# A change to a kernel

A Trainium2 kernel in raw Bass. Each change is traced through the code before it is run; then its result is given, and at the end why.

## The inputs

From the reference program:

~~~python
D_MODEL = 2048
BATCH = 1
SEQ = 512
DEPTH = 1
D_MIX = D_MODEL
WIDTH_A = D_MIX // 2
WIDTH_B = D_MIX - WIDTH_A
CHUNK = 128
HEADS_A = 8
DH_A = WIDTH_A // HEADS_A
HEADS_B = 16
DH_B = WIDTH_B // HEADS_B
Q_BLOCK = 128
EPS = 1e-6
SPLIT_SIZES = (WIDTH_A, WIDTH_A, WIDTH_A, WIDTH_B, WIDTH_B, WIDTH_B, WIDTH_B, HEADS_B)
D_IN = sum(SPLIT_SIZES)
DEPTH_2 = 2
GRID_W = 64
CTX_LEN = 256
GLA_HEADS = 4
GLA_DK = 256
GLA_DV = 256
GLA_KEY_W = GLA_HEADS * GLA_DK
GLA_VAL_W = GLA_HEADS * GLA_DV
GLA_GATE_RANK = 16
GLA_TAU = 16.0
GLA_CHUNK = 64
CONV_W = D_MODEL // 2
CONV_K = 3
POOL_W = D_MODEL
POOL_WINDOWS = (2, 4, 8, 16)
POOL_GROUP = POOL_W // len(POOL_WINDOWS)
E_SIZES = (GLA_KEY_W, GLA_VAL_W, GLA_GATE_RANK, GLA_GATE_RANK, GLA_KEY_W, GLA_VAL_W,
           CONV_W, CONV_W, CONV_W, CONV_W)
E_IN = sum(E_SIZES)
E_STATE_COLS = GLA_KEY_W + GLA_VAL_W + 2 * GLA_GATE_RANK
E_MIX = GLA_VAL_W + CONV_W
O_IN = 2 * POOL_W
LN_EPS = 1e-5
_drawn_inputs = setup_inputs
def setup_inputs(seed=0):
    out = dict(first_inputs(seed))
    for name, value in second_inputs(seed + 1).items():
        if name != "x":
            out[name + "_2"] = value
    return out
def setup_inputs(seed=0):
    import zlib
    import numpy as np
    out = dict(_drawn_inputs(seed))
    spreads = {}
    factors = {'b_ada': 4.917,
     'ln_v_b': 8.0,
     'ctx_2': 8.0,
     'c_ctx_2': 8.0,
     'b_ada_2': 6.424,
     'w_gate_f_2': 8.0,
     'b_gate_f_2': 8.0,
     'w_gate_b_2': 8.0,
     'b_gate_b_2': 8.0,
     'gla_norm_w_2': 47.913,
     'pool_scale_2': 46.305}
    for name, (base, spread) in spreads.items():
        noise = np.random.default_rng([zlib.crc32(name.encode()), seed]).standard_normal(out[name].shape)
        drawn = base * np.exp(spread * noise) if base else spread * noise
        out[name] = jnp.asarray(drawn.astype(out[name].dtype))
    for name, factor in factors.items():
        out[name] = (out[name] * factor).astype(out[name].dtype)
    return out
~~~

## The kernel

This version passes the check below. Parts that the changes do not touch are left out, as marked.

~~~python
import numpy as np
import concourse.bass as bass
from concourse import mybir
P = 128
D = 2048
S = 512
SC = 256
KT = D // P
GC = 512
NT = S // P
NTC = SC // P
EPS, LN_EPS = 1e-6, 1e-5
ALPHA = float(np.float32(4.0 ** 0.25))
TAU = 16.0
HEADS_A, HEADS_B, DH_B = 8, 16, 64
# ... lines 16 to 22 left out
def plan():
    g = []
    def add(name, w, col, n, mode, operand, kt=KT, tile0=0, tok=S, width=GC):
# ... lines 26 to 56 left out
    kc = 0
# ... lines 58 to 62 left out
    hosts = [("f", 0), ("q", 0), ("q", 1), ("k", 0), ("k", 1), ("v", 0), ("v", 1), ("gb", 0), ("gb", 1),
             ("wo1", 0), ("wo1", 1), ("wo1", 2), ("wo1", 3), ("ck", 1), ("cv", 0), ("ek", 1), ("eq", 0), ("eq", 1),
             ("ev", 0), ("ev", 1), ("egb", 1), ("wo2", 0), ("wo2", 1), ("wo2", 2), ("wo2", 3),
             ("xp", 1), ("xp", 2), ("xp", 3)]
    for x in g:
        if (x["name"], x["i"]) in hosts:
            x["part"] = 8 + hosts.index((x["name"], x["i"]))
    return g, first, total
GROUPS, FIRST, CHUNKS = plan()
DVE_EVAC = ("wo1", "wo2", "wo3", "xp", "pool")
N_START = 8
VEC = {}
# ... lines 75 to 82 left out
T_CROSS, T_TAKEN, T_OUT = 5, 1, 2
T_HEAD = T_ENTER + T_LOGIT + T_DIAGONAL
assert T_HEAD + sum(T_LEVEL) + T_CROSS + T_TAKEN + T_OUT == 2 * KT
assert KT in [T_HEAD + sum(T_LEVEL[:n + 1]) for n in range(len(LEVELS))]
# ... lines 87 to 92 stand in the diff
def k_tile(g, t):
    return WO2_TILES[t] if g["name"] == "wo2" else g["tile0"] + t
def split_behind(n, t):
    g = GROUPS[n]
# ... lines 97 to 109 left out
def early(n):
    if n and GROUPS[n - 1]["operand"] == GROUPS[n]["operand"] or GROUPS[n]["name"] in ("cr", "pool"):
# ... lines 112 to 120 left out
TMP = 0
AT_X_TOK, AT_START, AT_WS_RAW = 0, 8192, 16384
AT_RSTD_X, AT_PARK = 6144, 6656
START_RING, SLABS, SLAB = 6, 4, 4
# ... lines 125 to 129 left out
AT_CTOK, AT_KC, AT_VC, AT_RC, AT_WGC = 8704, 8704, 10752, 12800, 13056
# ... lines 131 to 138 left out
class Build:
    def __init__(self, nc, A, out):
# ... lines 141 to 144 left out
        self.op_hi = sb("op_hi", [P, KT, S], f32r)
        self.op_lo = sb("op_lo", [P, KT, S], f32r)
# ... lines 147 to 155 left out
        self.mod = sb("mod", [P, 144 + 32])
# ... lines 157 to 160 left out
        self.ps = nc.alloc_psum_tensor("ps", [P, 8, GC], f32)
# ... lines 162 to 170 left out
        self.c_sp = nc.dram_tensor("conv_spill", (P, 2 * GLA_HEADS, 4 * S), f32, kind="Internal").ap()
        self.sems = {}
        self.bank_free = [self.sem("even_banks_free"), self.sem("odd_banks_free")]
# ... lines 174 to 177 left out
    def at(self, word, *shape):
        n = 1
        for k in shape:
            n *= k
        assert word + n <= ARENA, (word, shape)
        v = self.arena[:, word:word + n]
        if len(shape) == 2:
            v = v.rearrange("p (a b) -> p a b", a=shape[0])
        if len(shape) == 3:
            v = v.rearrange("p (a b c) -> p a b c", a=shape[0], b=shape[1])
        return v
    def sem(self, name):
        if name not in self.sems:
            self.sems[name] = self.nc.alloc_semaphore(name)
        return self.sems[name]
    def weight(self, g):
        name, _, part = g["w"].partition(".")
# ... lines 195 to 204 left out
def ordinal(n):
    return sum(x["part"] is not None for x in GROUPS[:n])
# ... lines 207 to 211 left out
def sync_program(B, sp):
    A, sem, at = B.A, B.sem, B.at
# ... lines 214 to 234 left out
            sp.wait_ge(sem("part_tile"), 2 * (m - START_RING) + 2)
# ... lines 236 to 247 left out
        first = k_tile(g, 2 * m) - g["tile0"]
# ... lines 249 to 251 left out
    def modulation(n, m):
        part, o = GROUPS[n]["part"], ordinal(n)
# ... lines 254 to 261 left out
            sp.wait_ge(sem("part_tile"), KT * o + 2 * m - 2)
# ... lines 263 to 265 left out
        before = n and GROUPS[n - 1]["part"] is not None
# ... lines 267 to 321 left out
    def beside_store(k, i):
        sp.wait_ge(sem("beside_left"), i * 8 + (4 * k + 8))
        rows = B.c_sp[:, 2 * i + k, :] if isinstance(i, int) else \
            B.c_sp[:, bass.ds(i * 2 + k, 1), :].rearrange("p o w -> p (o w)")
        sp.dma_start(rows, B.a_raw[:, :, :, :].rearrange("p a b c -> p (a b c)")).then_inc(sem("beside_stored"), 16)
    def head_turn(i):
        g = GROUPS[FIRST["beside"]]
        for m in range(KT):
# ... lines 330 to 332 left out
            cols = slice(col, col + GC) if isinstance(i, int) else bass.ds(i * 2 * GC + col, GC)
# ... lines 334 to 367 left out
    for n, name in enumerate(names):
# ... lines 369 to 386 left out
        if name == "f":
            sp.wait_ge(sem("op_tile"), KT)
            sp.wait_ge(sem("va_used"), 4 * SLABS)
            for r, v in enumerate(("ln_v_g", "ln_v_b")):
                sp.dma_start(at(TMP, 2, 1024)[:, r, :], A[v].to_broadcast([P, 1024])).then_inc(sem("ln_rows_in"), 16)
        if name == "q" and g["i"] == 0:
            sp.wait_ge(sem("f_summed"), 1)
            sp.dma_start(B.f_sp, B.arena[96:112, AT_F:AT_F + S]).then_inc(sem("f_spilled"), 16)
            sp.wait_ge(sem("f_spilled"), 16)
            for b in range(NT):
                sp.dma_start(at(AT_FQ, NT, HEADS_B)[:, b, :],
# ... lines 398 to 404 stand in the diff
            gate_weights(B, sp, at(AT_WGC, 2, 1024), slice(0, 1024), sem("ctx_gates_in"))
    for j in range(4):
        sp.wait_ge(sem("out_rows"), j + 1)
        cols = slice(j * GC, (j + 1) * GC)
        sp.dma_start(B.out[0].rearrange("(t p) d -> p t d", p=P)[:, :, cols], at(AT_OUT, NT, D)[:, :, cols])\
            .then_inc(sem("out_done"), 16)
    sp.wait_ge(sem("out_done"), 64)
def gate_weights(B, sp, dst, cols, signal):
    for d, (w, b) in enumerate((("w_gate_f_2", "b_gate_f_2"), ("w_gate_b_2", "b_gate_b_2"))):
        sp.dma_start(dst[16 * d:16 * d + 16, d, :], B.A[w][0][:, cols]).then_inc(signal, 16)
        sp.dma_start(dst[32:33, d, :], B.A[b][0:1, cols]).then_inc(signal, 16)
N_ROW_LOADS = 12
LAG = 3
def pool_program(B, pool):
    nc, sem, at = B.nc, B.sem, B.at
# ... lines 420 to 427 left out
    n = FIRST["wo1"]
    pool.wait_ge(B.bank_free[n % 2], n // 2 + 1)
# ... lines 430 to 440 left out
def row_loads(B, act):
    A, sem = B.A, B.sem
    rows = B.Y[:, 15, :].rearrange("p (r c) -> p r c", c=P)
    loads = 0
    def vector(name, src):
        nonlocal loads
        k, n = VEC[name], src.shape[0]
        while n:
            r, q = divmod(k, P)
            m = min(n, P - q)
            act.dma_start(rows[q:q + m, r, :], src[0:m, :]).then_inc(sem("rows_in"), 16)
# ... lines 452 to 469 left out
def scalar_program(B, act):
    nc, sem, at, ps, Y = B.nc, B.sem, B.at, B.ps, B.Y
    ACT = mybir.ActivationFunctionType
    f32 = mybir.dt.float32
    Act = nc.scalar.activation
    def high_tile(c, width):
# ... lines 476 to 478 left out
        if c >= RING:
            act.wait_ge(sem("w_used"), c - RING + 1)
        Act(B.w_hi[:, c % RING, 0:width], B.w_raw[:, raw, c % 2, 0:width], ACT.Copy).then_inc(sem("hi_done"), 1)
    def step(n, t):
        c, k, width = GROUPS[n]["kc"], GROUPS[n]["kt"], GROUPS[n]["width"]
        after = GROUPS[n + 1]["width"] if n + 1 < len(GROUPS) else 0
# ... lines 485 to 488 left out
    def ahead(n):
        c, k, width = GROUPS[n]["kc"], GROUPS[n]["kt"], GROUPS[n]["width"]
        after = GROUPS[n + 1]["width"] if n + 1 < len(GROUPS) else 0
        if k == KT and after == width and not early(n) and not split_behind(n, 0) \
                and GROUPS[n]["name"] not in ("wo1", "ck", "cv", "wo2", "wo3"):
            with act.Fori(0, 2) as r:
                for t in range(c + 4, c + 12):
# ... lines 496 to 498 left out
                    act.wait_ge(sem("w_used"), r * 8 + (t - RING + 1))
                    Act(B.w_hi[:, t % RING, 0:width], B.w_raw[:, raw, t % 2, 0:width],
                        ACT.Copy).then_inc(sem("hi_done"), 1)
# ... lines 502 to 508 left out
    def split_beside(n, t):
        g = GROUPS[n]
        for operand, k in split_behind(n, t):
# ... lines 512 to 519 left out
            if g["name"] == "pool" and t == 0:
                act.wait_ge(B.bank_free[(n - 1) % 2], (n - 1) // 2 + 1)
            high_operand(k)
    def high_operand(k):
        Act(B.op_hi[:, k, :], Y[:, k, :], ACT.Copy).then_inc(sem("op_high"), 1)
# ... lines 525 to 532 left out
            high_tile(GROUPS[n]["kc"] + 4 + t, GC)
# ... lines 534 to 539 left out
    def split_hi(operand, src, tok=S, tiles=KT, ready=None):
        if operand:
            last = max(x["kc"] + x["kt"] for x in GROUPS if x["operand"] == operand - 1)
            act.wait_ge(sem("w_used"), last)
        for t in range(tiles):
# ... lines 545 to 550 stand in the diff
            return at(TMP, 4, S)[:, t % 4, 0:tok]
        split_hi(operand, src, tok)
    def norm():
        sqr = at(AT_SQ, 2, 2048)
        for j in range(4):
# ... lines 556 to 564 left out
        Act(r, r, ACT.Exp, scale=-0.5).then_inc(sem("deviation"), 1)
    def stream_squares(n, t):
        g = GROUPS[n]
        if not (g["name"] == "wo1" and g["i"] and t == 3 or g["name"] == "cr" and t == 0):
            return
        j = n - 1 - FIRST["wo1"]
        act.wait_ge(B.bank_free[(n - 1) % 2], (n - 1) // 2 + 1)
        if j:
            act.wait_ge(sem("stream_squares_added"), j)
        Act(at(AT_SQ, 2048), Y[:, 4 * j:4 * j + 4, :].rearrange("p a b -> p (a b)"),
            ACT.Square).then_inc(sem("stream_squared"), 1)
# ... lines 576 to 581 stand in the diff
            act.wait_ge(sem("variance"), 2)
            Act(at(AT_RSTD, S), at(AT_RSTD, S), ACT.Ln)
        if place == ("ck", 0, 3):
            nc.scalar.drain()
            Act(at(AT_RSTD, S), at(AT_RSTD, S), ACT.Exp, scale=-0.5).then_inc(sem("deviation"), 1)
        for d, at_tile in enumerate((5, 13)):
            if place == ("ck", 0, at_tile):
# ... lines 589 to 591 left out
            if place == ("ck", 0, at_tile + 1):
                nc.scalar.drain()
                Act(tc[:, d, :], tc[:, d, :], ACT.Exp, scale=-1.0)
            if place == ("ck", 0, at_tile + 2):
                nc.scalar.drain()
                Act(tc[:, d, :], tc[:, d, :], ACT.Ln, bias=1.0).then_inc(sem("ctx_log"), 1)
        for d, at_tile in enumerate((7, 11)):
            if place == ("ck", 1, at_tile):
                act.wait_ge(sem("ctx_sums"), d + 1)
                act.wait_ge(sem("ctx_gates"), d + 1)
                Act(pair(d, 0), context_banks(ps, 0), ACT.Exp, scale=1.0 / TAU)
                Act(pair(d, 1), context_banks(ps, 1), ACT.Exp, scale=1.0 / TAU).then_inc(sem("ctx_decays"), 1)
        if g["name"] == "cv" and not g["i"] and t in (1, 4, 7, 10):
            j = t // 3
            act.wait_ge(sem("normed"), j + 1)
            for k in range(4 * j, 4 * j + 4):
                scale = B.vec[:, VEC["final_g"] + k:VEC["final_g"] + k + 1]
# ... lines 609 to 611 left out
        if place == ("cv", 1, 9):
            act.wait_ge(sem("ctx_states"), 1)
            Act(states[:, 0:2, :], ps[:, 0:2, :], ACT.Copy)
            Act(states[:, 2:4, :], ps[:, 6:8, :], ACT.Copy).then_inc(sem("states_out"), 1)
        if place == ("ek", 0, 12):
            act.wait_ge(sem("ctx_states"), 2)
            Act(states[:, 4:8, :], ps[:, 4:8, :], ACT.Copy).then_inc(sem("states_out"), 1)
# ... lines 619 to 633 left out
    def deviation(k):
        act.wait_ge(sem("variance"), k + 3)
        r = at(AT_RSTD, S)
        Act(r, r, ACT.Ln, bias=B.eps[:, 0:1])
        nc.scalar.drain()
        Act(r, r, ACT.Exp, scale=-0.5).then_inc(sem("deviation"), 1)
# ... lines 640 to 642 left out
    def normed_operand():
        n = first_use(5)
        act.wait_ge(sem("w_used"), GROUPS[n]["kc"])
        for t in range(KT):
            act.wait_ge(sem("tile_normed"), t + 1)
            if t >= 4:
                act.wait_ge(sem("op_tile"), KT * 5 + t - 3)
# ... lines 650 to 652 left out
            Act(B.op_hi[:, t, :], x, ACT.Copy).then_inc(sem("op_high"), 1)
# ... lines 654 to 667 left out
    for t in range(KT):
        act.wait_ge(sem("turned"), t + 1)
        Act(Y[:, t, :], ps[:, 1 + t % 4, :], ACT.Copy).then_inc(sem("x_turned"), 1)
    norm()
    for slab in range(SLABS):
        for t in range(SLAB):
            k = SLAB * slab + t
            act.wait_ge(sem("modulated"), k + 1)
            Act(B.op_hi[:, k, :], slab_input(B, slab)[:, t, :], ACT.Copy).then_inc(sem("op_high"), 1)
    for c in range(4):
        high_tile(c, GROUPS[FIRST["f"]]["width"])
    for n, g in enumerate(GROUPS):
# ... lines 680 to 689 left out
        if name == "va":
            va = at(AT_VA, NT, 1024)[:, :, i * GC:(i + 1) * GC]
            if i == 0:
                act.wait_ge(sem("va_used"), 4 * (SLABS - 1) + 2)
                Act(va, ps[:, 0:4, :], ACT.Gelu).then_inc(B.bank_free[0], 1)
            else:
# ... lines 696 to 698 left out
                Act(va[:, 3, :], at(AT_PARK, S), ACT.Gelu).then_inc(B.bank_free[1], 1)
# ... lines 700 to 704 left out
        bank = 4 * (n % 2)
        free = B.bank_free[n % 2]
        if name not in DVE_EVAC:
            act.wait_ge(sem("w_used"), g["kc"] + g["kt"])
        banks = ps[:, bank:bank + 4, :]
        if name == "f":
# ... lines 711 to 713 left out
            Act(f, ps[96:112, bank, :], ACT.Identity, bias=B.bf[96:112, :]).then_inc(free, 1)
# ... lines 715 to 717 left out
            Act(f2, f2, ACT.Exp, scale=-1.0)
            nc.scalar.drain()
            Act(f2, f2, ACT.Ln, bias=1.0).then_inc(sem("f_log"), 1)
            act.wait_ge(sem("value_variance"), 1)
            Act(B.small[:, 0:4], B.small[:, 0:4], ACT.Sqrt).then_inc(sem("value_deviation"), 1)
        if name == "q":
            if i == 0:
                act.wait_ge(sem("spilled"), 16)
            Act(Y[:, 8 + 4 * i:12 + 4 * i, :], banks, ACT.Copy, scale=DH_B ** -0.5).then_inc(free, 1)
        if name == "k":
            Act(at(AT_K, 8, S)[:, 4 * i:4 * i + 4, :], banks, ACT.Copy).then_inc(free, 1)
        if name == "v":
            Act(at(AT_V, NT, 1024)[:, :, i * GC:(i + 1) * GC], banks, ACT.Copy).then_inc(free, 1)
# ... lines 731 to 734 left out
        if name in TMP_USERS:
            act.wait_ge(sem("tmp_free"), tmp_uses(n) + 1)
            Act(at(TMP, 4, S), banks, ACT.Silu).then_inc(sem("tmp_full"), 1)
            nc.scalar.drain().then_inc(free, 1)
        if name == "gb" and i == 1:
# ... lines 740 to 746 stand in the diff
            Act(at(AT_KC, NTC, 1024)[:, :, i * GC:(i + 1) * GC], ps[:, bank:bank + 2, :], ACT.Copy).then_inc(free, 1)
        if name == "cv":
            Act(at(AT_VC, NTC, 1024)[:, :, i * GC:(i + 1) * GC], ps[:, bank:bank + 2, :], ACT.Copy).then_inc(free, 1)
            if i == 1:
                from_mod(3)
        if name == "r":
            act.wait_ge(sem("gates_cleared"), 2)
            Act(B.arena[0:32, AT_RT:AT_RT + S], ps[0:32, bank, :], ACT.Copy).then_inc(free, 1)
        if name == "ek":
            act.wait_ge(sem("spilled"), 80)
            Act(Y[:, 4 * i:4 * i + 4, :], banks, ACT.Copy).then_inc(free, 1)
        if name == "eq":
            Act(Y[:, 8 + 4 * i:12 + 4 * i, :], banks, ACT.Copy, scale=DK ** -0.5).then_inc(free, 1)
        if name == "ev":
            Act(at(AT_VE, NT, 1024)[:, :, i * GC:(i + 1) * GC], banks, ACT.Copy).then_inc(free, 1)
# ... lines 762 to 792 left out
def modulated(operand):
    return MOD_OPERANDS[operand]
UNITS = NT * HEADS_B
def attention_scalar(B, act):
    nc, sem, at, ps, Y = B.nc, B.sem, B.at, B.ps, B.Y
    ACT = mybir.ActivationFunctionType
    Act = nc.scalar.activation
    logit, p_t = at(AT_LOGIT, 2, S), at(AT_PT, 2, S)
    kc = GROUPS[FIRST["ua"]]["kc"]
# ... lines 802 to 804 left out
    def high_to(tiles):
        nonlocal made
        while made < tiles:
# ... lines 808 to 810 left out
            act.wait_ge(sem("w_used"), c - RING + 1)
            Act(B.w_hi[:, c % RING, :], B.w_raw[:, c // 2 % RAW, c % 2, :], ACT.Copy).then_inc(sem("hi_done"), 1)
            made += 1
    def pair_out(q):
        act.wait_ge(sem("o_turned"), q + 3)
        Act(Y[:, 8 + q, :], ps[:, 6, :], ACT.Copy).then_inc(sem("o_taken"), 1)
    for u in range(UNITS + 1):
# ... lines 818 to 830 left out
        if u % 16 == 15:
            turn = u // 16
            act.wait_ge(sem("w_used"), kc + KT * (turn + 1))
# ... lines 834 to 844 left out
def gla_scalar(B, act):
    nc, sem, at, ps, Y = B.nc, B.sem, B.at, B.ps, B.Y
    ACT = mybir.ActivationFunctionType
    Act = nc.scalar.activation
# ... lines 849 to 852 left out
    kc = GROUPS[first]["kc"]
# ... lines 854 to 856 left out
    act.wait_ge(sem("part_tile"), KT * ordinal(first))
    with act.Fori(0, GLA_HEADS) as i:
        made = 4
        def high_to(tiles):
            nonlocal made
            while made < tiles:
# ... lines 863 to 865 left out
                act.wait_ge(sem("w_used"), i * 32 + (c - RING + 1))
                Act(B.w_hi[:, c % RING, :], B.w_raw[:, c // 2 % RAW, c % 2, :], ACT.Copy).then_inc(sem("hi_done"), 1)
                made += 1
        def leave(k):
            act.wait_ge(sem("w_used"), i * 32 + (kc + KT * (k + 1)))
            act.wait_ge(sem("beside_stored"), i * 32 + 16 * (k + 1))
            out = B.a_raw[:, :, :, :].rearrange("p a b c -> p (a b) c")
            for b in range(4):
                Act(out[:, b, :], ps[:, b, :], ACT.Copy).then_inc(sem("beside_left"), 1)
# ... lines 875 to 878 left out
        Act(M[:, 1, :, :], Y[:, bass.ds(i * 2 + 8, 2), :], ACT.Copy).then_inc(sem("head_staged"), 1)
# ... lines 880 to 883 left out
        Act(tmp, tmp, ACT.Exp, scale=-1.0)
        high_to(6)
        nc.scalar.drain()
        Act(tmp, tmp, ACT.Ln, bias=1.0).then_inc(sem("g_log"), 1)
        high_to(9)
        act.wait_ge(sem("totals"), i + 1)
        Act(B.small[:, 16:32], tot, ACT.Exp, scale=1.0 / TAU).then_inc(sem("block_decays"), 1)
        for n in range(len(LEVELS)):
            act.wait_ge(sem("distances"), i * len(LEVELS) + n + 1)
            x = level_buffer(B, n).rearrange("p w a s -> p (w a s)")
            Act(x, x, ACT.Exp, scale=1.0 / TAU).then_inc(sem("decays"), 1)
# ... lines 895 to 903 left out
        Act(tmp[:, 2:4, :], E, ACT.Exp, scale=1.0 / TAU).then_inc(sem("cross_decays"), 1)
        high_to(32)
        act.wait_ge(sem("cross_scores"), i + 1)
        for j in range(NT):
            if j:
                last = Act(am[:, j, 0:P * j], ps[:, 4 + j, 0:P * j], ACT.Copy)
            if j < NT - 1:
                last = Act(am[:, j, P * (j + 1):S], ps[:, 4 + j, P * (j + 1):S], ACT.Copy)
# ... lines 912 to 920 left out
        Act(at(AT_R, 1, S), at(AT_R, 1, S), ACT.Exp, scale=-0.5).then_inc(sem("o_deviation"), 1)
        high_to(36)
    nc.scalar.drain().then_inc(B.bank_free[(FIRST["egb"] - 1) % 2], GLA_HEADS)
    nc.scalar.drain().then_inc(B.bank_free[FIRST["egb"] % 2], GLA_HEADS)
def tensor_program(B, pe):
    nc, sem, at, ps, Y = B.nc, B.sem, B.at, B.ps, B.Y
    f32 = mybir.dt.float32
    mm = nc.tensor.matmul
    def turn(out, src, rows=P):
        return nc.tensor.transpose(out, src, B.ident[0:rows, 0:rows])
    def reduce_parts(parity, out, vectors=2):
        for v in range(vectors):
            for j in range(4):
                last = mm(out[:, 4 * v + j:4 * v + j + 1], B.acc[:, parity, v, j * P:(j + 1) * P], B.ones[:, 0:1],
# ... lines 935 to 940 stand in the diff
        hi, lo = B.w_hi[:, slot, :], B.w_lo[:, slot, :]
        if g["mode"] == "T":
            w, tok = g["width"], g["tok"]
            blocks = [(j, min(P, w - j * P)) for j in range((w + P - 1) // P)]
            for j, m in blocks:
                if left:
                    left(j)
                if j == 2 and t == 0 and g["name"] in ("wo2", "wo3") and g["i"] == 2:
                    pe.wait_ge(sem("shift_taken"), ("wo2", "wo3").index(g["name"]) + 1)
                if j == 3 and taken is not None:
# ... lines 951 to 957 stand in the diff
                          start=False, stop=last_t)
        else:
            for j in range(g["tok"] // P):
                if j == 3 and taken is not None:
# ... lines 962 to 968 stand in the diff
        return last
    def group(n, r=None):
        g = GROUPS[n]
        c = lambda v, per: v if r is None else r * per + v
        if n >= 2:
            pe.wait_ge(B.bank_free[n % 2], c(n // 2, 1))
        pending = n >= 2 and GROUPS[n - 2]["part"] is not None
        taken = c(ordinal(n - 1), 2) if pending else None
        hook = n >= 1 and GROUPS[n - 1]["part"] is not None
        if g["name"] in ("ek", "r") and n in (FIRST["ek"], FIRST["r"]):
# ... lines 979 to 985 stand in the diff
                pe.wait_ge(sem("shift_added"), ("wo2", "wo3").index(g["name"]) + 1)
                mm(ps[:, 4 * ((n + 1) % 2) + 2, :], B.ones, at(AT_SUM, S), start=True, stop=True)\
                    .then_inc(sem("shift_summed"), 1)
            context_beside(n, t)
            if hook and t == 5:
                o = ordinal(n)
                pe.wait_ge(sem("part_tile"), c(KT * o, 2 * KT))
                pe.wait_ge(B.bank_free[(n - 1) % 2], c((n - 1) // 2 + 1, 1))
                reduce_parts((o - 1) % 2, ps[:, 4 * ((n + 1) % 2) + 3, :],
                             2 if ctx_part(GROUPS[n - 1]["part"]) else 1).then_inc(sem("part_summed"), 1)
    def last_sums(k):
        n = FIRST[("wo2", "wo3")[k]] + 3
        bank = 4 * ((n + 1) % 2)
        pe.wait_ge(B.bank_free[(n - 1) % 2], (n - 1) // 2 + 1)
        pe.wait_ge(sem("squares_added"), 3 * k + 3)
        mm(ps[:, bank, :], B.ones, at(AT_SUM, S), start=True, stop=False)
        mm(ps[:, bank + 1, :], B.ones, at(AT_QSUM, S), start=True, stop=False)
        for t in range(4):
            pe.wait_ge(sem("centred"), 7 * k + 4 + t)
            last = mm(ps[:, bank, :], B.ones, Y[:, 12 + t, :], start=False, stop=t == 3)
# ... lines 1006 to 1017 left out
    def context_logits(d):
        if d == 0:
            pe.wait_ge(B.bank_free[FIRST["cr"] % 2], FIRST["cr"] // 2 + 1)
            pe.wait_ge(sem("part_taken"), ordinal(FIRST["cr"]))
# ... lines 1022 to 1031 left out
    def context_sums(d):
# ... lines 1033 to 1037 left out
        for t in range(NTC):
            for c in range(2):
                out = ps[:, CONTEXT_BANKS[2 * t + c], :]
                last = mm(out, tri, la[:, 2 * t + c, :], start=True, stop=t != d)
                if t == d:
                    last = mm(out, B.ones, la[:, 2 * (1 - t) + c, :], start=False, stop=True)
        last.then_inc(sem("ctx_sums"), 1)
    def context_states(half):
        cv = FIRST["cv"] + half
        pe.wait_ge(B.bank_free[cv % 2], cv // 2 + 1)
        if half:
            pe.wait_ge(sem("states_out"), 1)
        else:
            pe.wait_ge(sem("ctx_keys"), 2)
            pe.wait_ge(sem("ctx_decays"), 2)
            pe.wait_ge(sem("part_taken"), ordinal(FIRST["cv"]))
        keys, vc = at(AT_TC, 2, 2, 1024), at(AT_VC, NTC, 1024)
        banks = (4, 5, 6, 7) if half else (0, 1, 6, 7)
        for k in range(2):
            h = 2 * half + k
            for d in range(2):
                for a in range(2):
                    for t in range(NTC):
                        last = mm(ps[:, banks[2 * k + d], a * DK:(a + 1) * DK],
# ... lines 1062 to 1069 stand in the diff
        if place == ("ck", 0, 4):
            context_logits(0)
        if place == ("ck", 0, 12):
            context_logits(1)
        if place == ("ck", 1, 6):
            context_sums(0)
        if place == ("ck", 1, 10):
            context_sums(1)
        if place == ("cv", 1, 7):
            context_states(0)
        if place == ("ek", 0, 3):
            context_states(1)
    rows = Y[:, 15, :].rearrange("p (r c) -> p r c", c=P)
    pe.wait_ge(sem("rows_in"), 16 * N_ROW_LOADS)
    pe.wait_ge(sem("const_in"), 16)
    for r in range((NVEC + P - 1) // P):
        k = min(P, NVEC - r * P)
        last = turn(ps[:, 0, r * P:r * P + k], rows[0:k, r, :], k)
    last.then_inc(sem("columns"), 1)
    pe.wait_ge(sem("x_in"), 16)
    x_tok = at(AT_X_TOK, NT, D)
    for t in range(KT):
# ... lines 1092 to 1095 left out
        last.then_inc(sem("turned"), 1)
    pe.wait_ge(sem("ws_in"), 16)
    for h in range(HEADS_A):
        last = turn(ps[:, 5 + h // 4, h % 4 * P:(h % 4 + 1) * P], at(AT_WS_RAW, HEADS_A, P)[:, h, :])
# ... lines 1100 to 1118 left out
    for slab in range(SLABS):
        for m in value_order(slab):
# ... lines 1121 to 1126 left out
            for k in range(2):
                if slab < SLABS - 1 and b % 4 == 3 and k == 1:
                    reduce_slab(slab + 1)
                for j in range(3 if b % 2 else 4):
                    if b % 2 == 0 and j == 0:
                        pe.wait_ge(sem("modulated"), va_block(b)[1] + k + 1)
# ... lines 1133 to 1137 left out
    F = FIRST
    group(F["f"])
    run(F["q"], 1)
    run(F["k"], 1)
    run(F["v"], 1)
    mixer_tensor(B, pe, reduce_parts)
    attention_tensor(B, pe, tile_products)
# ... lines 1145 to 1161 stand in the diff
    group(F["ek"])
    group(F["r"])
    group(F["r"] + 1)
    run(F["eq"], 1)
    run(F["ev"], 1)
    o = ordinal(F["beside"])
    pe.wait_ge(sem("part_taken"), o - 1)
    pe.wait_ge(sem("part_tile"), KT * o)
    reduce_parts((o - 1) % 2, ps[:, 7, :], 1).then_inc(sem("part_summed"), 1)
    gla_tensor(B, pe, tile_products)
    run(F["egb"], 1)
    run(F["wo2"], 1)
    run(F["wo2"] + 2, 1)
    last_sums(0)
    run(F["xp"], 1)
    run(F["xp"] + 2, 1)
    run(F["gt"], 1)
    run(F["gt"] + 2, 1)
    for i in range(4):
        group(F["pool"] + i)
    run(F["wo3"], 2)
# ... lines 1183 to 1192 left out
def mixer_tensor(B, pe, reduce_parts):
    nc, sem, at, ps, Y = B.nc, B.sem, B.at, B.ps, B.Y
    mm = nc.tensor.matmul
    for n in (FIRST["v"], FIRST["v"] + 1):
        pe.wait_ge(B.bank_free[n % 2], n // 2 + 1)
    o = ordinal(FIRST["v"] + 2)
    pe.wait_ge(sem("part_taken"), o - 1)
    pe.wait_ge(sem("part_tile"), KT * o)
    reduce_parts((o - 1) % 2, ps[:, 7, :]).then_inc(sem("part_summed"), 1)
    pe.wait_ge(sem("value_normed"), 2)
    for h in range(HEADS_A):
        if h == HEADS_A - 1:
            pe.wait_ge(sem("part_taken"), o)
# ... lines 1206 to 1214 left out
def attention_tensor(B, pe, tile_products):
    nc, sem, at, ps, Y = B.nc, B.sem, B.at, B.ps, B.Y
    mm = nc.tensor.matmul
    keys, v = at(AT_K, 8, S), at(AT_V, NT, 1024)
    logit, p_t, o_tok = at(AT_LOGIT, 2, S), at(AT_PT, 2, S), at(AT_OTOK, 2, NT, P)
    kc = GROUPS[FIRST["ua"]]["kc"]
    def tile(s):
        turn, t = divmod(s, KT)
        pe.wait_ge(sem("hi_done"), kc + s + 1)
        def left(bank):
            pe.wait_ge(sem("gate_left"), 4 * turn + bank + 1)
        tile_products(GROUPS[FIRST["ua"] + turn], 0, (kc + s) % RING, t, kc + s + 1, left=left if t == 0 else None)\
            .then_inc(sem("w_used"), 1)
# ... lines 1228 to 1232 left out
    for s in range(UNITS + 2):
        outputs = (s - 11) // 8 if s >= 11 and s % 8 == 3 else None
        if s < UNITS:
            pair, half, b = s // 8, s // 4 % 2, s % 4
            rows = slice(DH_B * half, DH_B * (half + 1))
            pe.wait_ge(sem("score_slots"), s + 1)
            mm(ps[:, 4 + s % 2, 0:P * (b + 1)], Y[rows, 8 + pair, b * P:(b + 1) * P],
               keys[rows, pair, 0:P * (b + 1)], start=True, stop=True).then_inc(sem("scores"), 1)
# ... lines 1241 to 1266 left out
def gla_tensor(B, pe, tile_products):
    nc, sem, at, ps = B.nc, B.sem, B.at, B.ps
    mm = nc.tensor.matmul
# ... lines 1270 to 1275 left out
    kc = GROUPS[FIRST["beside"]]["kc"]
    with pe.Fori(0, GLA_HEADS) as i:
# ... lines 1278 to 1287 left out
                    .then_inc(sem("w_used"), 1)
# ... lines 1289 to 1292 left out
        pe.wait_ge(sem("part_taken"), ordinal(FIRST["beside"]))
# ... lines 1294 to 1340 left out
        for a in range(2):
            cols = slice(a * P, (a + 1) * P)
# ... lines 1343 to 1355 left out
def vector_program(B, dve):
    nc, sem, at, ps, Y = B.nc, B.sem, B.at, B.ps, B.Y
# ... lines 1358 to 1360 left out
    def low_tile(c, width):
        dve.wait_ge(sem("hi_done"), c + 1)
        if c >= RING:
            dve.wait_ge(sem("w_used"), c - RING + 1)
        V.tensor_tensor(B.w_lo[:, c % RING, 0:width], B.w_raw[:, c // 2 % RAW, c % 2, 0:width],
                        B.w_hi[:, c % RING, 0:width].bitcast(f32), ALU.subtract).then_inc(sem("lo_done"), 1)
    def part_tile(n, t):
        part, o = GROUPS[n]["part"], ordinal(n)
        vectors = [(VEC["c"] if part < 12 else VEC["c2"])] + ([VEC["cc"]] if ctx_part(part) else [])
        if o:
            dve.wait_ge(B.a_in[t // 2 % 2], 16 * (4 * (o - 1) + t // 4 + 1))
            x = B.a_raw[:, t // 2 % 2, t % 2, :]
        else:
            k = SLABS * KT + t // 2
            dve.wait_ge(B.start_in[k % START_RING], 16 * (k // START_RING + 1))
            x = at(AT_START, START_RING, 2, GC)[:, k % START_RING, t % 2, :]
        if o or t:
            dve.wait_ge(sem("part_tile"), KT * o + t)
        for v, first in enumerate(vectors):
            col = B.vec[:, first + t:first + t + 1]
            sums = B.acc[:, o % 2, v, :]
            if t == 0:
                last = V.tensor_scalar(sums, x, col, None, ALU.mult)
            else:
                last = V.scalar_tensor_tensor(out=sums, in0=x, scalar=col, in1=sums, op0=ALU.mult, op1=ALU.add)
        last.then_inc(sem("part_tile"), 1)
# ... lines 1387 to 1397 stand in the diff
                if CONV_AT[j] == (g["i"], t):
                    conv_tile(j)
    def begun(n):
        return POOL_STEPS if n and GROUPS[n - 1]["name"] == "xp" else early(n)
    def ahead(n):
        g = GROUPS[n]
        c, k, width, part = g["kc"], g["kt"], g["width"], g["part"]
        after = GROUPS[n + 1]["width"] if n + 1 < len(GROUPS) else 0
        before = GROUPS[n - 1]["part"] if n else None
        if k == KT and after == width and not begun(n) and part is None and before is None and g["name"] != "egb" \
                and not split_behind(n, 0) and g["name"] not in ("ck", "cv", "wo3"):
            with dve.Fori(0, 2) as r:
                for t in range(8):
                    x = c + 4 + t
                    dve.wait_ge(sem("hi_done"), r * 8 + (x + 1))
                    dve.wait_ge(sem("w_used"), r * 8 + (x - RING + 1))
# ... lines 1414 to 1442 left out
    def take_part(part, bank, count):
# ... lines 1444 to 1447 left out
        V.drain().then_inc(sem("part_taken"), 1)
    def put_part(part, sums, col):
        bias = B.vec[:, VEC["b_ada"] + 4 * part:VEC["b_ada"] + 4 * part + 4]
# ... lines 1451 to 1454 left out
    def split_lo(t, src, tok=S, signal=True):
        V.tensor_tensor(B.op_lo[:, t, 0:tok], src, B.op_hi[:, t, 0:tok].bitcast(f32), ALU.subtract)\
            .then_inc(sem("op_tile"), 1)
    def last_use(operand):
        return max(x["kc"] + x["kt"] for x in GROUPS if x["operand"] == operand)
    def modulate(operand, shift, scale, src, tok=S, ready=None):
        if operand:
            dve.wait_ge(sem("w_used"), last_use(operand - 1))
        buf = at(TMP, 4, S)
        base = modulated(operand)
        V.drain()
        n = first_use(operand)
        for t in range(KT + 2):
            if t < KT:
                if t >= 4:
                    dve.wait_ge(sem("op_tile"), KT * operand + t - 3)
                if ready:
                    ready(t)
                V.tensor_scalar(buf[:, t % 4, 0:tok], src(t), B.mod[:, scale + t:scale + t + 1],
                                B.mod[:, shift + t:shift + t + 1], ALU.mult, ALU.add).then_inc(sem("modulated"), 1)
            if t >= 2:
                u = t - 2
                dve.wait_ge(sem("op_high"), KT * operand + u + 1)
                dve.wait_ge(sem("modulated"), base + u + 1)
                split_lo(u, buf[:, u % 4, 0:tok], tok)
                if 4 <= u < 4 + early(n):
                    step(n, u - 4)
    def low_operand(operand, k):
        dve.wait_ge(sem("op_high"), split_count(operand, k))
        split_lo(k, Y[:, k, :])
    def split_beside(n, t):
        for operand, k in split_behind(n, t):
# ... lines 1487 to 1514 left out
    def statistics_beside(n, t):
# ... lines 1516 to 1527 left out
        if i and t == SQUARED_AT:
# ... lines 1529 to 1534 left out
            if i == 3 and not k:
                b, gain = (B.vec[:, VEC[v]:VEC[v] + 16] for v in ("ln_b", "ln_g"))
                shift, scale = B.mod[:, 96:112], B.mod[:, 112:128]
# ... lines 1538 to 1544 left out
    def statistics(k):
        n = FIRST[("wo2", "wo3")[k]] + 3
        bank = 4 * ((n + 1) % 2)
# ... lines 1548 to 1565 left out
    def normed_operand():
# ... lines 1567 to 1569 left out
        for p in range(KT // 2):
            for t in (2 * p, 2 * p + 1):
                dve.wait_ge(sem("op_high"), KT * 5 + t + 1)
                split_lo(t, at(TMP, 4, S)[:, t % 4, :])
# ... lines 1574 to 1578 left out
    def stream_statistics(n, t):
        g = GROUPS[n]
        if not (g["name"] == "wo1" and g["i"] and t == SQUARED_AT or g["name"] == "cr" and t == SQUARED_AT):
            return
        j = n - FIRST["wo1"]
        dve.wait_ge(sem("stream_squared"), j)
        add_tiles(AT_SQUARES, at(AT_SQ, 4, S), j == 1)
# ... lines 1586 to 1593 stand in the diff
            V.tensor_scalar(at(AT_RSTD, S), ps[:, 7, :], 1.0 / D, EPS, ALU.mult, ALU.add).then_inc(sem("variance"), 1)
        for j, chunk_at in enumerate(((0, 6), (0, 11), (1, 6), (1, 12))):
            if place == ("ck",) + chunk_at:
                dve.wait_ge(sem("deviation"), 2)
                norm_chunk(j)
        for d, gates_at in enumerate(((0, 8), (1, 2))):
            if place == ("ck",) + gates_at:
# ... lines 1601 to 1605 left out
        for d in range(2):
            if place == ("cv", 1, 1 + 2 * d):
                dve.wait_ge(sem("ctx_decays"), d + 1)
                for k in (FIRST["ck"], FIRST["ck"] + 1):
                    dve.wait_ge(B.bank_free[k % 2], k // 2 + 1)
# ... lines 1611 to 1630 left out
    def slab_columns(slab):
        dve.wait_ge(sem("start_summed"), slab + 1)
        k = SLAB * slab
        bias = B.vec[:, VEC["b_ada"]:VEC["b_ada"] + 32].rearrange("p (v c) -> p v c", v=2)[:, :, k:k + SLAB]
        mod = B.mod[:, 0:32].rearrange("p (v c) -> p v c", v=2)[:, :, k:k + SLAB]
# ... lines 1636 to 1640 left out
    def slab_normed(slab):
        if slab >= 2:
            dve.wait_ge(sem("va_used"), 4 * (slab - 1))
            dve.wait_ge(sem("op_high"), SLAB * (slab - 1))
# ... lines 1645 to 1647 left out
    def slab_modulated(slab):
        x = slab_input(B, slab)
        for t in range(SLAB):
            k = SLAB * slab + t
            V.tensor_scalar(x[:, t, :], x[:, t, :], B.mod[:, 16 + k:17 + k], B.mod[:, k:k + 1],
                            ALU.mult, ALU.add).then_inc(sem("modulated"), 1)
    def slab_low(slab, t):
        k = SLAB * slab + t
        dve.wait_ge(sem("op_high"), k + 1)
        dve.wait_ge(sem("modulated"), k + 1)
# ... lines 1658 to 1703 left out
    def scaled(m):
        def ready(t):
# ... lines 1706 to 1713 left out
    for n, g in enumerate(GROUPS):
# ... lines 1715 to 1728 left out
        bank = 4 * (n % 2)
# ... lines 1730 to 1732 left out
            dve.wait_ge(sem("w_used"), g["kc"] + g["kt"])
# ... lines 1734 to 1786 left out
        if name in TMP_USERS:
# ... lines 1788 to 1792 left out
            V.tensor_tensor(Y[:, t:t + 4, :], Y[:, t:t + 4, :], at(TMP, 4, S), ALU.mult).then_inc(sem("tmp_free"), 1)
            if name in ("gb", "egb") and i == 1:
                V.drain().then_inc(sem("mixer_out"), 1)
                last_tiles(GROUPS[n + 1]["operand"])
        if name in ("wo1", "wo2", "wo3"):
# ... lines 1798 to 1802 left out
            for t in range(4):
                f = 4 * i + t
                last = V.scalar_tensor_tensor(out=Y[:, f, :], in0=ps[:, bank + t, :],
                                              scalar=B.mod[:, gate + f:gate + f + 1], in1=x[:, t, :],
# ... lines 1807 to 1816 left out
                V.tensor_tensor(s, Y[:, 0:2, :], Y[:, 2:4, :], ALU.add)
                V.drain()
                add_pair(AT_SUM)
                V.drain().then_inc(sem("shift_added"), 1)
            if k and i in (1, 2):
# ... lines 1822 to 1830 stand in the diff
                normed_operand()
            if name == "wo3" and i == 3:
                norm_tiles(0, 1)
                norm_tiles(1, 1)
                for t in range(2, KT, 2):
                    norm_tiles(t, 2)
        if name == "cv" and i == 1:
            modulate(3, 48, 64, y_tile, ready=scaled(1))
# ... lines 1839 to 1842 left out
        if name == "pool":
            if i == 0:
                m = FIRST["gt"] + 3
                for k in (m - 1, m):
                    dve.wait_ge(B.bank_free[k % 2], k // 2 + 1)
            for t in range(4):
                f = 4 * i + t
                last = V.scalar_tensor_tensor(out=Y[:, f, :], in0=ps[:, bank + t, :],
# ... lines 1851 to 1855 left out
def attention_vector(B, dve):
    nc, sem, at, ps, Y = B.nc, B.sem, B.at, B.ps, B.Y
# ... lines 1858 to 1860 left out
    kc = GROUPS[FIRST["ua"]]["kc"]
# ... lines 1862 to 1865 left out
    def low_to(tiles):
        nonlocal made
        while made < tiles:
            c = kc + made
            dve.wait_ge(sem("hi_done"), c + 1)
            dve.wait_ge(sem("w_used"), c - RING + 1)
# ... lines 1872 to 1875 left out
    def gated(turn):
        i = turn % 2
        dve.wait_ge(sem("tmp_full"), turn + 1)
# ... lines 1879 to 1916 left out
    nc, sem, at, ps, Y = B.nc, B.sem, B.at, B.ps, B.Y
# ... lines 1918 to 1926 left out
    kc = GROUPS[FIRST["beside"]]["kc"]
# ... lines 1928 to 1935 left out
                dve.wait_ge(sem("w_used"), i * 32 + (c - RING + 1))
# ... lines 1937 to 1960 left out
        both = Y.rearrange("p (w t) s -> p w t s", w=2)[:, :, bass.ds(i * 2, 2), :]
# ... lines 1962 to 2039 left out
    nc, sem, at, Y = B.nc, B.sem, B.at, B.Y
# ... lines 2041 to 2065 left out
        last = V.scalar_tensor_tensor(out=out[:, :, r, :], in0=out[:, :, r, :], scalar=1.0 / (b - a),
                                      in1=g[:, :, r, :], op0=ALU.mult, op1=ALU.subtract)
# ... lines 2068 to 2071 left out
    B = Build(nc, A, out)
# ... lines 2073 to 2119 left out
~~~

## The check

Each version is built for the chip and then run in the instruction-level simulator with its race detector on. The run must end, and the outputs must be finite and agree with the reference within bounds. A version can fail by a data race, a semaphore race, a deadlock, NaN or inf, wrong values, a read of memory that it has not written, or a refusal by the build. The simulator fills memory that was never written with NaN and refuses most reads of bytes that still belong to an earlier tile.

## Change 1, to the kernel above

~~~diff
--- before.py
+++ after.py
@@ -87,6 +87,8 @@
 CONTEXT_BANKS = (2, 3, 6, 7)
 def context_banks(ps, half):
     return ps[:, CONTEXT_BANKS[2 * half]:CONTEXT_BANKS[2 * half] + 2, :]
+def context_slot(ps, k):
+    return ps[:, 4 + k // 2 % 3, SC * (k % 2):SC * (k % 2) + SC]
 def first_use(operand):
     return next(n for n, x in enumerate(GROUPS) if x["operand"] == operand)
 WO2_TILES = (0, 1, 2, 3, 8, 9, 10, 11, 12, 13, 14, 15, 4, 5, 6, 7)
@@ -398,7 +400,7 @@
                              B.f_sp[:, b * P:(b + 1) * P].rearrange("h p -> p h")).then_inc(sem("f_cols_in"), 16)
         if name in ("wo1", "wo2", "wo3"):
             residual(n)
-        if name == "wo1" and g["i"] == 3:
+        if name == "wo1" and g["i"] == 2:
             sp.dma_start(at(AT_CTOK, NTC, D), A["ctx_2"][0].rearrange("(n p) d -> p n d", p=P)).then_inc(sem("ctx_in"), 16)
         if name == "cr":
             sp.wait_ge(sem("gates_cleared"), 1)
@@ -545,6 +547,18 @@
             Act(B.op_hi[:, t, 0:tok], src(t), ACT.Copy).then_inc(sem("op_high"), 1)
             if 4 <= t < 4 + early(first_use(operand)):
                 step(first_use(operand), t - 4)
+    def context_operand(k):
+        last_host = FIRST["wo1"] + (2 if k < 12 else 3)
+        act.wait_ge(sem("part_taken"), ordinal(last_host))
+        act.wait_ge(sem("ctx_turned"), k // 2 * 2 + 2)
+        if k >= 4:
+            act.wait_ge(sem("op_tile"), KT * 2 + k - 3)
+        act.wait_ge(sem("w_used"), GROUPS[FIRST["wo1"] + 3]["kc"] + k + 1)
+        x = at(TMP, 4, S)[:, k % 4, 0:SC]
+        Act(x, context_slot(ps, k), ACT.Identity, scale=B.mod[:, 160 + k:161 + k], bias=B.mod[:, 144 + k:145 + k])\
+            .then_inc(sem("modulated"), 1)
+        nc.scalar.drain()
+        Act(B.op_hi[:, k, 0:SC], x, ACT.Copy).then_inc(sem("op_high"), 1)
     def from_mod(operand, tok=S, m=None):
         def src(t):
             act.wait_ge(sem("modulated"), modulated(operand) + t + 1)
@@ -576,6 +590,8 @@
     def context_beside(n, t):
         g = GROUPS[n]
         place = (g["name"], g["i"], t)
+        if place[:2] == ("wo1", 3) and t:
+            context_operand(t - 1)
         tc = at(AT_TC, 2, 2048)
         pair = lambda d, half: at(AT_TC + 2048 * d + 1024 * half, 2, GC)
         if place == ("ck", 0, 2):
@@ -740,7 +756,7 @@
             act.wait_ge(sem("mixer_out"), 1)
             last_tiles(1)
         if name == "wo1" and i == 3:
-            from_mod(2, SC)
+            context_operand(KT - 1)
         if name == "cr":
             Act(B.arena[0:32, AT_RC:AT_RC + SC], ps[0:32, bank, 0:SC], ACT.Copy).then_inc(free, 1)
         if name == "ck":
@@ -935,6 +951,7 @@
                           start=True, stop=True)
         return last
     def tile_products(g, n, slot, t, low, taken=None, left=None):
+        operand_low = KT * g["operand"] + g["tile0"] + t + 1
         bank = 4 * (n % 2)
         k = k_tile(g, t)
         first, last_t = t == 0, t == g["kt"] - 1
@@ -951,7 +968,9 @@
                     pe.wait_ge(sem("part_taken"), taken)
                 cols = slice(j * P, j * P + m)
                 mm(ps[0:m, bank + j, 0:tok], hi[:, cols], B.op_hi[:, k, 0:tok], start=first, stop=False)
-                mm(ps[0:m, bank + j, 0:tok], hi[:, cols], B.op_lo[:, k, 0:tok], start=False, stop=False)
+            pe.wait_ge(sem("op_tile"), operand_low)
+            for j, m in blocks:
+                mm(ps[0:m, bank + j, 0:tok], hi[:, j * P:j * P + m], B.op_lo[:, k, 0:tok], start=False, stop=False)
             pe.wait_ge(sem("lo_done"), low)
             for j, m in blocks:
                 last = mm(ps[0:m, bank + j, 0:tok], lo[:, j * P:j * P + m], B.op_hi[:, k, 0:tok],
@@ -962,7 +981,9 @@
                     pe.wait_ge(sem("part_taken"), taken)
                 rows = slice(j * P, j * P + P)
                 mm(ps[:, bank + j, :], B.op_hi[:, k, rows], hi, start=first, stop=False)
-                mm(ps[:, bank + j, :], B.op_lo[:, k, rows], hi, start=False, stop=False)
+            pe.wait_ge(sem("op_tile"), operand_low)
+            for j in range(g["tok"] // P):
+                mm(ps[:, bank + j, :], B.op_lo[:, k, j * P:j * P + P], hi, start=False, stop=False)
             pe.wait_ge(sem("lo_done"), low)
             for j in range(g["tok"] // P):
                 last = mm(ps[:, bank + j, :], B.op_hi[:, k, j * P:j * P + P], lo, start=False, stop=last_t)
@@ -979,7 +1000,7 @@
             pe.wait_ge(sem("states_out"), 1 + (n == FIRST["r"]))
         for t in range(g["kt"]):
             pe.wait_ge(sem("hi_done"), c(g["kc"] + t + 1, 32))
-            pe.wait_ge(sem("op_tile"), KT * g["operand"] + g["tile0"] + t + 1)
+            pe.wait_ge(sem("op_high"), KT * g["operand"] + g["tile0"] + t + 1)
             tile_products(g, n, (g["kc"] + t) % RING, t, c(g["kc"] + t + 1, 32),
                           taken if t == 0 else None).then_inc(sem("w_used"), 1)
             if g["name"] in ("wo2", "wo3") and g["i"] == 1 and t == SHIFT_AT:
@@ -1062,8 +1083,23 @@
                                   keys[:, d, t, h * DK + a * P:h * DK + (a + 1) * P],
                                   vc[:, t, h * DK:(h + 1) * DK], start=t == 0, stop=t == 1)
         last.then_inc(sem("ctx_states"), 1)
+    def turn_context(t):
+        n = FIRST["cr"] - 2
+        pe.wait_ge(B.bank_free[n % 2], n // 2 + 1)
+        pe.wait_ge(sem("ctx_in"), 16)
+        if t >= 6:
+            pe.wait_ge(sem("modulated"), modulated(2) + t - 4)
+        for k in (t, t + 1):
+            for j in range(NTC):
+                last = turn(context_slot(ps, k)[:, j * P:(j + 1) * P], at(AT_CTOK, NTC, D)[:, j, k * P:(k + 1) * P])
+        last.then_inc(sem("ctx_turned"), 2)
     def context_beside(n, t):
         place = (GROUPS[n]["name"], GROUPS[n]["i"], t)
+        if place[:2] == ("wo1", 3):
+            if t % 2 == 0:
+                turn_context(t)
+            if t == KT - 1:
+                pe.wait_ge(sem("modulated"), modulated(2) + KT)
         if place == ("ck", 0, 1):
             pe.wait_ge(sem("stream_squares_added"), 4)
             mm(ps[:, 7, :], B.ones, at(AT_SQUARES, S), start=True, stop=True).then_inc(sem("squares_summed"), 4)
@@ -1145,17 +1181,6 @@
     run(F["gb"], 1)
     run(F["wo1"], 1)
     run(F["wo1"] + 2, 1)
-    pe.wait_ge(sem("ctx_in"), 16)
-    c_tok = at(AT_CTOK, NTC, D)
-    for n in range(F["cr"] - 2, F["cr"]):
-        pe.wait_ge(B.bank_free[n % 2], n // 2 + 1)
-    for t in range(KT):
-        if t >= 4:
-            pe.wait_ge(sem("modulated"), modulated(2) + t - 3)
-        for j in range(NTC):
-            last = turn(ps[:, t % 4, j * P:(j + 1) * P], c_tok[:, j, t * P:(t + 1) * P])
-        last.then_inc(sem("ctx_turned"), 1)
-    pe.wait_ge(sem("modulated"), modulated(2) + KT)
     group(F["cr"])
     run(F["ck"], 1)
     run(F["cv"], 1)
@@ -1387,11 +1412,14 @@
     def step(n, t):
         g = GROUPS[n]
         after = GROUPS[n + 1]["width"] if n + 1 < len(GROUPS) else 0
+        hosts = g["part"] is not None and g["name"] != "f"
+        if hosts and t == KT - 1:
+            part_tile(n, t)
         if t < g["kt"] - 4:
             low_tile(g["kc"] + 4 + t, g["width"])
         elif after:
             low_tile(g["kc"] + 4 + t, after)
-        if g["part"] is not None and g["name"] != "f":
+        if hosts and t < KT - 1:
             part_tile(n, t)
         if g["name"] == "egb":
             for j in range(8):
@@ -1586,8 +1614,13 @@
         if j == 4:
             add_pair(AT_SQUARES)
         V.drain().then_inc(sem("stream_squares_added"), 1)
+    def context_low(k):
+        dve.wait_ge(sem("op_high"), KT * 2 + k + 1)
+        split_lo(k, at(TMP, 4, S)[:, k % 4, 0:SC], SC)
     def context_beside(n, t):
         place = (GROUPS[n]["name"], GROUPS[n]["i"], t)
+        if place[:2] == ("wo1", 3) and t >= 2:
+            context_low(t - 2)
         pair = lambda base, d, half: at(base + 2048 * d + 1024 * half, 2, GC)
         if place == ("ck", 0, 2):
             dve.wait_ge(sem("squares_summed"), 8)
@@ -1822,9 +1855,8 @@
                 V.drain().then_inc(sem("centred"), 1)
                 add_tiles(AT_SUM, Y[:, 4 * i:4 * i + 4, :])
             if name == "wo1" and i == 3:
-                def turned(t):
-                    dve.wait_ge(sem("ctx_turned"), t + 1)
-                modulate(2, 144, 160, lambda t: ps[:, t % 4, 0:SC], SC, ready=turned)
+                context_low(KT - 2)
+                context_low(KT - 1)
             if k and i == 3:
                 statistics(k - 1)
             if name == "wo2" and i == 3:
~~~

### Trace

1. Hunks in order:
- `context_slot`: PSUM banks 4 to 6, two 256-column halves per bank.
- SP issues the `AT_CTOK` load at wo1 i=2 instead of i=3.
- ACT gains `context_operand(k)`: reads PSUM and `B.mod`, writes TMP and `op_hi`, raises `modulated` and `op_high`.
- ACT calls it at wo1/3 for t>=1, and k=15 after the loop, in place of `from_mod(2, SC)`.
- PE `tile_products` puts an `op_tile` wait before the low products; `group` waits `op_high` first.
- PE `turn_context` runs beside wo1/3; the old block before cr goes.
- DVE `step` puts `part_tile` before `low_tile` at t=15.
- DVE `context_low` replaces `modulate(2, ...)`.

2. Banks. Do slots 4 to 6 collide with wo1/3's accumulation? `va` i=0 frees `bank_free[0]`, so it has even parity. The group count before wo1 is partly left out. The old cr hook and `ck` fix it: squares go to bank 7 and context sums to banks 2, 3, 6, 7 beside ck, whose output is two banks, so ck/0 and wo1/3 sit at 0 to 3 and cr at 4. Bank 7 receives the hook's `reduce_parts` at t=5 (`4 * ((n + 1) % 2) + 3`). Slots use 4, 5, 6 only.

3. First use of those banks. `turn_context(0)` waits `bank_free` for n=cr-2, which is wo1/2, the last group in banks 4 to 7. DVE evacuates it after all its tiles and without needing wo1/3. The source is awaited by `ctx_in` >= 16.

4. Slot reuse. t=0 fills k=0,1 (bank 4); t=2 bank 5; t=4 bank 6. t=6 returns to bank 4 and waits `modulated` >= base+2, so k=0,1 are read. t=8 waits base+4 for bank 5. t=14 has 14//2%3=1, bank 5, and waits base+10; its previous users were k=8,9. ACT waits `ctx_turned` >= k//2*2+2, so both halves of a bank are written before it is read. The engines never share a bank, which is the PSUM collision rule in the Trainium skill's PSUM page.

5. Operand overwrite. k=0: ACT waits `w_used` >= kc+1, raised on the last product of tile 0 of wo1/3, the final user of operand 1. The Trainium skill's TensorE page has matmuls complete in program order, so the earlier `op_lo` products are finished too. DVE writes `op_lo[k]` after `op_high` >= 32+k+1, which follows that ACT wait. k=15 waits kc+16, raised before PE's t=15 hook.

6. TMP ring. k=4 waits `op_tile` >= 33, meaning `context_low(0)` has read slot 0. k=15 needs 44, `context_low(11)`, done at DVE t=13. Between the TMP write and ACT's own reading stands `nc.scalar.drain()`, and `op_high` comes after it, so DVE sees both.

7. Does TMP overlap ACT's `AT_SQ` square at wo1/3 t=3? The constant is left out. In the passing code the cr t=0 square waits only for wo1/3's `bank_free` and the previous sum, both raised before DVE's last `split_lo` reads of TMP. An overlap there would already have raced, so the last TMP tiles, at least, are clear of it. The residual buffer's address is left out.

8. Cycle test at the first trip. ACT t=1 waits for PE tile 0 and turn 0. PE tile 0 uses high tile kc, made four steps before. DVE t=2 waits for `op_high` 33 from ACT t=1. Middle: PE t=8 needs k=3, made at ACT t=4. Last: PE t=15 waits base+16; ACT needs `ctx_turned` 16 (PE t=14), `w_used` kc+16, `op_tile` 44. None leads back to PE's wait. DVE's `context_low(14)` and `(15)` follow evacuation and delay nobody before cr.

9. Modulation columns. k<12 reads shift 144+k and scale 160+k, parts 12 to 14 and 16 to 18. Hosts give part 18 to wo1/1 and 19 to wo1/2. `ordinal(wo1+2)` counts hosts through wo1/1, and `ordinal(wo1+3)` through wo1/2. Thus k=12..15 wait for part 19. Its reduction is at PE t=5; ACT wants it at t=13. The DVE step that takes it is left out; it would close a cycle if placed after `context_low(12)` at t=14, which no printed line shows.

10. Does `modulated`, now raised by ACT, become ambiguous? Earlier increments are DVE's from operand 0, seen by ACT long before. Later ones come from `modulate(3)` on DVE, after `context_low(15)` waited on an `op_high` that follows every ACT increment. The two sets are ordered.

11. The `op_high` wait. Both counters gain 16 per operand; `low_operand` waits `op_high` at `split_count`, so DVE follows ACT's order. The low products wait `op_tile` at the old number. Attention and the GLA loop also call `tile_products`; `op_tile` is never reset, so their fixed counts hold in every trip. Each bank still starts with its `start=first` high product; the low ones have `start=False`.

12. `part_tile` first at t=15: could it need data that SP loads only after `low_tile(15)`? Its `a_in` target uses t//2%2 and t//4, equal for t=14 and 15, and t=14 is already awaited before. No new dependence arises.

13. Removed waits. The old block waited for wo1/3's evacuation; cr uses bank 4, and its t=5 hook and ck/0 wait for it themselves. cr's overwrite of bank 4 follows `modulated` base+16. Bank 7's reuse at ck/0 follows the part-19 take through ACT's `part_taken` wait.

14. Early `AT_CTOK` load, words 8704 to 12799. It still follows `residual(2)`. The waits inside `residual` and its buffers are left out; no printed wo1 access touches that range before ck.

15. Legality: ACT reads PSUM with [P,1] scale and bias, fp32 transposes land within one bank, and `Identity` is already in use.

16. Weighing: no fault follows from the printed lines. The riskiest access is ACT's overwrite of `op_hi[:, k]` while wo1/3 runs, closed by `act.wait_ge(sem("w_used"), ... + k + 1)`. Doubt remains over residual addresses and the take's position. The forecast is a pass.

Verdict before the run: it passes the check (chance of passing: 80 in 100).

### Result

The version passed the check.

## Why change 1 passed

A near version failed with a data race:

~~~text
PsumBankConflict: PSUM bank conflict (core 0): Activation READ(ps) and the earlier PE WRITE(ps) both use PSUM bank 4, partitions 0-31, and nothing orders them: the earlier instruction is PE instruction #3727 and engine Activation is only synchronized with PE instructions through #3725.
Prior Instruction I-17247 :  PE Matmult out=[dt.float32@ps_set+2432:[[4096, 128], [1, 128]]] in=[dt.float32@const_set:[[1408, 128], [1, 128]], dt.float32@arena_set+10880:[[17408, 128], [1, 128]]] start_tensor_calc=True stop_tensor_calc=True is_transpose=True tile_size=(128, 128) tile_position=(0, 0)  update:S[ctx_turned]++1
[cut]
~~~

From that version to this one:

~~~diff
--- before.py
+++ after.py
@@ -90,5 +90,4 @@
 def context_slot(ps, k):
     return ps[:, 4 + k // 2 % 3, SC * (k % 2):SC * (k % 2) + SC]
-CONTEXT_SLOTS = 6
 def first_use(operand):
     return next(n for n, x in enumerate(GROUPS) if x["operand"] == operand)
@@ -552,5 +551,5 @@
         last_host = FIRST["wo1"] + (2 if k < 12 else 3)
         act.wait_ge(sem("part_taken"), ordinal(last_host))
-        act.wait_ge(sem("ctx_turned"), k + 1)
+        act.wait_ge(sem("ctx_turned"), k // 2 * 2 + 2)
         if k >= 4:
             act.wait_ge(sem("op_tile"), KT * 2 + k - 3)
@@ -1089,13 +1088,15 @@
         pe.wait_ge(B.bank_free[n % 2], n // 2 + 1)
         pe.wait_ge(sem("ctx_in"), 16)
-        if t >= CONTEXT_SLOTS:
-            pe.wait_ge(sem("modulated"), modulated(2) + t - CONTEXT_SLOTS + 1)
-        for j in range(NTC):
-            last = turn(context_slot(ps, t)[:, j * P:(j + 1) * P], at(AT_CTOK, NTC, D)[:, j, t * P:(t + 1) * P])
-        last.then_inc(sem("ctx_turned"), 1)
+        if t >= 6:
+            pe.wait_ge(sem("modulated"), modulated(2) + t - 4)
+        for k in (t, t + 1):
+            for j in range(NTC):
+                last = turn(context_slot(ps, k)[:, j * P:(j + 1) * P], at(AT_CTOK, NTC, D)[:, j, k * P:(k + 1) * P])
+        last.then_inc(sem("ctx_turned"), 2)
     def context_beside(n, t):
         place = (GROUPS[n]["name"], GROUPS[n]["i"], t)
         if place[:2] == ("wo1", 3):
-            turn_context(t)
+            if t % 2 == 0:
+                turn_context(t)
             if t == KT - 1:
                 pe.wait_ge(sem("modulated"), modulated(2) + KT)
~~~

The delicate place is PSUM banks 4 to 6, where `context_slot` packs two tiles into each bank: PE fills them and ACT reads them inside one group. ACT's `act.wait_ge(sem("ctx_turned"), k // 2 * 2 + 2)` makes both halves complete before either is read. `turn_context` fills both in one call, and from t=6 waits `modulated(2) + t - 4`, so both earlier readers of the bank are done.

The near version waited only `k + 1` and turned one tile per step. Its message names a PE transpose at `ps_set+2432`. Since 2432 = 4*512 + 256 + 128, this is the second block of the upper half of bank 4. Its source `arena_set+10880` = 8704 + 2048 + 128 is tile k=1, j=1. The ACT reader is likely k=0, whose wait for 1 leaves that transpose unordered.

The old reuse wait was also short: at t=6 it asked for base+1, so k=1 in the same bank could still be unread (not run as a separate failure).

The deciding rule is per bank, although the columns are disjoint. The message states it. The Trainium skill's PSUM page says the same per bank and quadrant, with `PSUM_COLLISION` on the chip.

The trace in hindsight. The forecast was right. Step 4 decided it: base+2 at t=6, base+4 at t=8, base+10 at t=14, and both halves awaited before a read all recount correctly.

Step 2 is false in "The old cr hook and ck fix it": banks 2, 3, 6, 7 beside a two-bank ck suit either parity. What fixes it is `context_states(0)` writing (0, 1, 6, 7) beside cv/1, which puts cv/1 at 4 and wo1/3 at 0; the conclusion stands.

Step 16 ranks the `op_hi` overwrite as riskiest; the near run points to the shared bank.

Steps 7, 9 and 14 rested on left-out addresses, on where DVE takes the part, and on `residual`. The pass settles those doubts for the simulator only.

To carry over. When a change packs two tiles into one PSUM bank and lets one engine read while another fills, count both the read wait and the reuse wait per bank, not per half.
